# A change to a kernel

A Trainium2 kernel in raw Bass. Each change is traced through the code before it is run; then its result is given, and at the end why.

## The inputs

From the reference program:

~~~python
D_MODEL = 1024
BATCH = 1
SEQ = 256
DEPTH = 1
D_A = D_MODEL
K_A = 3
D_B = D_MODEL
K_B = 31
N_MEM = 256
N_HEADS = 4
HEAD_DIM = D_MODEL // N_HEADS
D_ATT = N_HEADS * HEAD_DIM
N_BRANCH = 3
D_FF = 2816
K_F = 3
EPS = 1e-6
IN_SPLITS = (3 * D_A, 3 * D_A + 2 * D_B, 3 * D_A + 2 * D_B + D_ATT)
D_IN = 3 * D_A + 2 * D_B + D_ATT + N_BRANCH * D_MODEL
DEPTH_2 = 2
GRID_W = 64
HEAD_DIM_2 = 64
Q_BLOCK = 128
ROPE_THETA = 10000.0
A_HEADS = 8
A_KV_HEADS = 2
B_HEADS = 8
B_Q_RANK = 384
B_KV_RANK = 256
B_NOPE = 64
B_ROPE = 32
B_V = 64
C_HEADS = 16
C_WIN_ROWS = 8
C_WIN_COLS = 16
D_FF_2 = 4 * D_MODEL
A_Q = A_HEADS * HEAD_DIM_2
A_KV = A_KV_HEADS * HEAD_DIM_2
EVEN_SPLITS = (A_Q, A_Q + A_KV, A_Q + 2 * A_KV, A_Q + 2 * A_KV + B_Q_RANK,
               A_Q + 2 * A_KV + B_Q_RANK + B_KV_RANK)
EVEN_IN = A_Q + 2 * A_KV + B_Q_RANK + B_KV_RANK + B_ROPE
MIX_WIDTH = A_HEADS * HEAD_DIM_2 + B_HEADS * B_V
C_WIDTH = C_HEADS * HEAD_DIM_2
N_EVEN = (DEPTH_2 + 1) // 2
def setup_inputs(seed=0):
    out = dict(first_inputs(seed))
    for name, value in second_inputs(seed + 1).items():
        if name != "x":
            out[name + "_2"] = value
    return out
def setup_inputs(seed=0):
    import zlib
    import numpy as np
    out = dict(_drawn_inputs(seed))
    spreads = {}
    factors = {'norm_mem_g': 8.0,
     'b_gate': 8.0,
     'conv_b_bias': 3.004,
     'ln_b_g': 6.469,
     'ln_b_b': 6.22,
     'norm_ffn_g': 3.825,
     'norm_mix_2': 3.0,
     'ev_a_q_norm_2': 8.0,
     'ev_a_k_norm_2': 8.0,
     'ev_b_q_norm_2': 8.0,
     'ev_b_kv_norm_2': 8.0,
     'od_rpb_2': 5.035}
    for name, (base, spread) in spreads.items():
        noise = np.random.default_rng([zlib.crc32(name.encode()), seed]).standard_normal(out[name].shape)
        drawn = base * np.exp(spread * noise) if base else spread * noise
        out[name] = __import__('jax').numpy.asarray(drawn.astype(out[name].dtype))
    for name, factor in factors.items():
        out[name] = (out[name] * factor).astype(out[name].dtype)
    return out
~~~

## The kernel

This version passes the check below. Parts that the changes do not touch are left out, as marked.

~~~python
from contextlib import ExitStack
import concourse.bass as bass
from concourse import mybir
F32 = mybir.dt.float32
F32R = mybir.dt.float32r
ACT = mybir.ActivationFunctionType
ALU = mybir.AluOpType
AX = mybir.AxisListType
P = 128
S = 256
T = S // P
D = 1024
# ... lines 13 to 16 left out
BW = 512
# ... lines 18 to 25 left out
MEM_HEADS, MEM_HD = 4, 256
A_HEADS, A_KV, B_HEADS, HD = 8, 2, 8, 64
B_NOPE, B_ROPE = 64, 32
B_QK = B_NOPE + B_ROPE
B_Q_RANK, B_KV_RANK = 384, 256
EV_IN = 1440
Z_K, Z_V, Z_CQ, Z_CKV, Z_KR = 512, 640, 768, 1152, 1408
C_HEADS = 16
GRID_W = 64
RPB_H, RPB_W = 15, 31
FAR = 1.0e30
V_CONVB, V_CONVA, V_MIX, V_MEM, V_GATE, V_CBIAS, V_LNG, V_LNB, V_FFN = 0, 31, 34, 35, 36, 39, 40, 41, 42
# ... lines 38 to 43 left out
G_QK = G_F2A + 2 * FP
G_V, G_ODO = G_QK + 8, G_QK + 12
# ... lines 46 to 50 left out
PHASES = [
# ... lines 52 to 58 left out
    ("qk", {0: 2, 1: 2, 2: 2, 3: 2}), ("v", HIGH4), ("att3", HEADS16), ("od_out", HIGH4),
# ... lines 60 to 75 left out
def two_blocks(nc, d, out):
    with ExitStack() as ctx:
# ... lines 78 to 89 left out
        o_up = sb("o_up", [P, 4 * S], F32R)
        o_low = sb("o_low", [P, 4 * S], F32R)
        kreg = sb("kreg", [P, 2048])
        vreg = sb("vreg", [P, 2048])
        qreg = sb("qreg", [P, 2048])
        gates = sb("gates", [P, 3 * KD * S])
        merged = sb("merged", [P, KD * S])
        UP = K_B - 1 + S
# ... lines 98 to 104 left out
        ps = ctx.enter_context(nc.psum_tensor("ps", [P, 8, BW], F32))
# ... lines 106 to 124 left out
        v_tok = vreg[:, :].rearrange("p (t n) -> p t n", t=T)
# ... lines 126 to 130 left out
        kvb = qreg[:, :].rearrange("p (t n) -> p t n", t=T)
# ... lines 132 to 138 left out
        dumped = (o_up, o_low)
# ... lines 140 to 142 left out
        rpb = misc[:, 0:16 * 219].rearrange("p (h n) -> p h n", h=C_HEADS)
        bias = gates[:, 0:16 * 384].rearrange("p (h j k) -> p h j k", h=C_HEADS, j=6)
        prob = work[:, 512:2048].rearrange("p (b t n) -> p b t n", b=3, t=T)
        UNIT_Q, UNIT_K, UNIT_V, UNIT = 0, 512, 1024, 1536
# ... lines 147 to 169 left out
        qk_hi, qk_lo, v_hi, v_lo, v_zero = sem("qk_hi"), sem("qk_lo"), sem("v_hi"), sem("v_lo"), sem("v_zero")
# ... lines 171 to 177 left out
        norm_sum, ln_dg, ln_bc = sem("norm_sum"), sem("ln_dg"), sem("ln_bc")
        h_sq, h_ss, h_ms, h_r, h_n = sem("h_sq"), sem("h_ss"), sem("h_ms"), sem("h_r"), sem("h_n")
        l_sq, l_ms, l_r, l_x, l_tr, l_hi = sem("l_sq"), sem("l_ms"), sem("l_r"), sem("l_x"), sem("l_tr"), sem("l_hi")
        rope_a, rope_b, ev_tr, bias_step = sem("rope_a"), sem("rope_b"), sem("ev_tr"), sem("bias_step")
        out_done = sem("out_done")
        block = ctx.enter_context(nc.Block())
        def heads_mem():
            units = [dict(q=(qreg[:, BW * h:BW * h + BW], P, BW), k=(kreg[:, BW * h:BW * h + BW], P, BW),
                          v=v_tok[:, :, h * MEM_HD:(h + 1) * MEM_HD], rows=(slice(0, P),),
                          chunks=(((0, 0), (S, S)),)) for h in range(MEM_HEADS)]
            return units
        def heads_even():
            both = (slice(0, HD), slice(HD, P))
            units = [dict(q=(qT_a[:, S * c:S * c + S], P, S), k=(kT_a, P, S),
                          v=z[:, :, Z_V:Z_V + P].rearrange("p t (h n) -> p t h n", h=2), rows=both,
                          chunks=(((0, 0),), ((0, 0),))) for c in range(A_HEADS // 2)]
            for unit in units[2:]:
                unit["same_keys"] = True
            rows = (slice(0, B_QK),) * 2
            units += [dict(q=(kreg[0:B_QK, BW * c:BW * c + BW], B_QK, BW), k=(vreg[0:B_QK, BW * c:BW * c + BW], B_QK, BW),
                           v=kvb.rearrange("p t (h n) -> p t h n", h=B_HEADS)[:, :, 2 * c:2 * c + 2, HD:P], rows=rows,
                           chunks=(((0, 0),), ((S, S),))) for c in range(B_HEADS // 2)]
# ... lines 200 to 208 stand in the diff
            "att3": (heads_odd(), 2, 12, 20, True, 2),
        }
        HEADS, PAIRS = 16, 8
        OUT = {"att2": G_EVO, "att3": G_ODO}
        O_BASE = {"att2": 4, "att3": 12}
        WEIGHTS_HI = {"att2": {7: G_EVO + 3, 11: G_F2A}, "att3": {1: G_ODO + 2, 7: G_ODO + 3, 11: G_F2B}}
        WEIGHTS_LO_POOL = {"att2": {0: G_EVO + 1, 4: G_EVO + 2}, "att3": {4: G_ODO + 2, 9: G_ODO + 3, 13: G_F2B}}
        WEIGHTS_LO_DVE = {"att2": {10: G_EVO + 3, 14: G_F2A}, "att3": {}}
        def shared_side(name, u):
            return name == "att2" and u in (2, 3)
        def values_ready(name, u):
            return {"att1": u + 1, "att2": 5 + u - (1 if u == 2 else 2 if u > 2 else 0), "att3": 11 + u}[name]
# ... lines 221 to 231 stand in the diff
                return part[:, UNIT_V:UNIT_V + T * 256].rearrange("p (t h n) -> p t h n", t=T, h=4)[:, :, 0:3:2, 0:HD]
            return qk, (unit["v"], v_place(hi_part), v_place(lo_part))
        @block.sync
        def _(sp):
            x_rows = d["x"].rearrange("(t p) n -> p t n", p=P)
            for t in range(T):
                sp.dma_start(x[:, t, :], x_rows[:, t, :]).then_inc(x_in[t], 16)
            def load(g, src, kk, i=0):
                n = src.shape[-1]
                if g >= R or not isinstance(i, int):
                    sp.wait_ge(lo_ready[g % R], g // R + i)
                sp.dma_start(raw[:, g % R, 0:kk * n].rearrange("p (k n) -> p k n", k=kk),
                             src).then_inc(raw_in[g % R], 16)
            def cols(w, c0):
                return d[w].rearrange("(k p) n -> p k n", p=P)[:, :, bass.ds(c0, 256)]
            def rows(w, k0, kk):
                return d[w].rearrange("(k p) n -> p k n", p=P)[:, bass.ds(k0, kk), :]
            for j, c0 in enumerate((3 * D, 4 * D, 5 * D)):
                load(G_UGQ + j, cols("w_in", c0), KD)
            with sp.Fori(1, 4) as i:
                for j, c0 in enumerate((3 * D, 4 * D, 5 * D)):
                    load(G_UGQ + j, cols("w_in", c0 + 256 * i), KD, i)
# ... lines 254 to 266 left out
            for i in range(4):
                load(G_WO + i, rows("w_o", 2 * i, 2), 2)
            load(G_FFN1, cols("w_up", 0), KD)
            load(G_FFN1 + 1, cols("w_up", D_FF), KD)
            with sp.Fori(0, FG - 1) as i:
                load(G_FFN1 + 2, cols("w_up", 256 * i + 256), KD, i)
                load(G_FFN1 + 3, cols("w_up", D_FF + 256 * i + 256), KD, i)
                load(G_FFN1 + 4, rows("w_down", 2 * i, 2), 2, i)
            load(G_EV - 1, rows("w_down", 2 * FG - 2, 2), 2)
            for i in range(8):
                load(G_EV + i, rows("ev_w_in", i, 1), 1)
            for i in range(3):
                load(G_UQ + i, rows("uq", i, 1), 1)
            load(G_UKV, rows("ukv", 0, 2), 2)
            for i in range(4):
                load(G_EVO + i, rows("ev_w_out", 2 * i, 2), 2)
            def ffn2(g0, up, down):
                load(g0, cols(up, 0), KD)
                with sp.Fori(0, (FP - 1) // 3) as i:
                    for j in range(3):
                        load(g0 + 1 + 2 * j, cols(up, 768 * i + 256 * (j + 1)), KD, 2 * i)
                        load(g0 + 2 + 2 * j, rows(down, 6 * i + 2 * j, 2), 2, 2 * i)
                load(g0 + 2 * FP - 1, rows(down, 2 * FP - 2, 2), 2)
# ... lines 290 to 295 left out
            for i in range(4):
                load(G_V + i, d["od_w_qkv"].rearrange("(k p) n -> p k n", p=P)[:, 2 * i:2 * i + 2, 2 * D:3 * D], 2)
            for i in range(4):
                load(G_ODO + i, rows("od_w_out", 2 * i, 2), 2)
# ... lines 300 to 306 left out
        def _(pool):
# ... lines 308 to 325 left out
            def lower(places):
                for src, up, low in places:
                    last = nc.gpsimd.tensor_tensor(out=low, in0=src, in1=up.bitcast(F32), op=ALU.subtract)
# ... lines 329 to 337 left out
            def lo(g, i=0):
                pool.wait_ge(hi_ready, g + 1 + R * i)
                nc.gpsimd.tensor_tensor(out=wlo[:, g % R, :], in0=raw[:, g % R, :], in1=whi[:, g % R, :].bitcast(F32),
                                        op=ALU.subtract).then_inc(lo_ready[g % R], 1)
            def attention(name):
                units, H, u0, n0, biased, k = ATT[name]
                for part, u in (("qk", 0), ("v", 0), ("qk", 1), ("qk", 2), ("v", 1), ("qk", 3), ("v", 2), ("v", 3)):
                    pool.wait_ge(qk_hi if part == "qk" else v_hi, u + 1)
                    qk, v = unit_parts(u, units[u], H)
                    if part == "qk":
                        lower(qk).then_inc(qk_lo, 1)
                    else:
                        lower([v]).then_inc(v_lo, 1)
                    if part == "qk" and u == 3:
# ... lines 352 to 354 left out
            def woven_heads(name):
                units, H, u0, n0, biased, k = ATT[name]
                def queries_keys(u):
                    pool.wait_ge(qk_hi, u0 + u + 1)
                    lower(unit_parts(u, units[u], H)[0]).then_inc(qk_lo, 1)
                def values(u):
# ... lines 361 to 364 left out
                    elif name == "att3":
                        for b in (4, 6):
                            pool.wait_ge(bank_read[b], USES["v"][b] + 1)
                    src, up, low = unit_parts(u, units[u], H)[1]
                    nc.gpsimd.tensor_copy(up, src).then_inc(v_hi, 1)
                    pool.wait_ge(v_hi, values_ready(name, u))
                    lower([(src, up, low)]).then_inc(v_lo, 1)
                pieces = []
                queries_keys(0)
                queries_keys(1)
                values(0)
                values(1)
                for i in range(HEADS):
# ... lines 378 to 384 left out
                    if i % 2 == 0 and u + 2 < PAIRS:
                        queries_keys(u + 2)
# ... lines 387 to 391 left out
            for c in CONV_POOL:
                pool.wait_ge(glu, 2 + c // 2)
                dst = conv[:, c * S:(c + 1) * S]
                for k in range(K_B):
                    src, w = misc[:, c * UP + k:c * UP + k + S], gain(V_CONVB + k, c)
                    if k == 0:
                        nc.gpsimd.tensor_scalar(dst, src, w, gain(V_CBIAS, c), ALU.mult, ALU.add).then_inc(pool_tap, 1)
                    else:
                        tap = work[:, S * (k % 2):S * (k % 2) + S]
                        nc.gpsimd.tensor_scalar(tap, src, w, None, ALU.mult).then_inc(pool_mul, 1)
# ... lines 402 to 427 left out
            for half in range(2):
                src = bass.AP(d["rpb_rev"].tensor, (5 - half) * RPB_W + 15 - 63,
                              [[1, GRID_W], [RPB_H * RPB_W, C_HEADS], [1, 219]])
                pool.dma_start(rpb[64 * half:64 * half + 64], src).then_inc(rpb_in, 16)
            pool.wait_ge(rpb_in, 32)
            steps = 0
            for h in range(C_HEADS):
# ... lines 435 to 448 left out
            woven_heads("att3")
# ... lines 450 to 452 left out
        def _(act):
            def hi(g, i=0):
                if isinstance(i, int):
                    g, i = g + R * i, 0
                    if g >= G_END:
                        return
                act.wait_ge(raw_in[g % R], 16 * (g // R + 1) + 16 * i)
                if g >= R:
                    act.wait_ge(slot_used, g - R + 1 + R * i)
                nc.scalar.activation(whi[:, g % R, :], raw[:, g % R, :], ACT.Copy).then_inc(hi_ready, 1)
            def squares(name, src, ready=None):
                n = NORMS.index(name)
                for b in range(2 * T):
# ... lines 466 to 469 left out
                    last = nc.scalar.activation(dumped[t][:, half], src[:, t, half], ACT.Square,
# ... lines 471 to 479 left out
            def square_of_rows(name, t, m, dump=None):
                c = T * NORMS.index(name) + t
                half = slice(BW * m, BW * m + BW)
                rows = dumped[t][:, half] if dump is None else dump[:, D * t + BW * m:D * t + BW * m + BW]
                last = nc.scalar.activation(rows, x[:, t, half], ACT.Square, accum_out=ss[:, c, m:m + 1])
# ... lines 485 to 498 left out
            def split_upper(unit_places):
                for src, upper, _lower in unit_places:
                    last = nc.scalar.activation(upper, src, ACT.Copy)
                return last
            def queries_keys(name, u):
                units, H, u0, n0, biased, k = ATT[name]
                if u >= 2:
                    act.wait_ge(at_s, n0 + H * (u - 1))
                split_upper(unit_parts(u, units[u], H)[0]).then_inc(qk_hi, 1)
            def values(name, u):
                units, H, u0, n0, biased, k = ATT[name]
                if u >= 2:
                    act.wait_ge(at_v, n0 + H * (u - 1))
                split_upper([unit_parts(u, units[u], H)[1]]).then_inc(v_hi, 1)
            def zeros_beside_values(parts):
                for part in parts:
                    gap = part[:, UNIT_V:UNIT_V + T * 256].rearrange("p (t n) -> p t n", t=T)[:, :, HD:P]
                    nc.scalar.activation(gap, ident[:, :].rearrange("p (t n) -> p t n", t=T), ACT.Copy,
                                         scale=0.0).then_inc(v_zero, 1)
# ... lines 518 to 525 left out
            def exponentials(name, i):
                units, H, u0, n0, biased, k = ATT[name]
                act.wait_ge(at_nm, n0 + i + 1)
                for t in range(T):
                    src = bsc[:, i % 2, t, :] if biased else bank(i % 2, t * S, t * S + S)
                    last = nc.scalar.activation(bank(i % 2, t * S, t * S + S), src, ACT.Exp,
                                                bias=att_nmax[:, 2 * (i % 2) + t:2 * (i % 2) + t + 1],
                                                scale=-1.0 if biased else 1.0,
                                                accum_out=att_sum[:, 16 * t + i:16 * t + i + 1])
                last.then_inc(at_e, 1)
            def attention(name):
                units, H, u0, n0, biased, k = ATT[name]
                N = len(units)
                for i in range(N + 3):
                    n = n0 + i
                    if i < N:
                        exponentials(name, i)
                    if 2 <= i < N + 2:
                        act.wait_ge(at_t, n - 1)
                        if i >= 4:
                            act.wait_ge(at_v, n - 3)
                        nc.scalar.activation(unit_hi[i % 2][:, PT], bank(2 + i % 2), ACT.Copy).then_inc(at_h, 1)
                    if i == 1:
                        queries_keys(name, 3)
                    if i >= 4 and i - 2 < N:
                        values(name, i - 2)
                act.wait_ge(at_v, n0 + N)
                for b in range(4):
                    nc.scalar.activation(p_hi[:, BW * b:BW * (b + 1)], bank(4 + b), ACT.Copy).then_inc(o_hi, 1)
            def woven_heads(name, late=None):
                units, H, u0, n0, biased, k = ATT[name]
                def output_upper(u):
                    act.wait_ge(at_v, n0 + 2 * u + 2)
                    if u >= 4:
                        act.wait_ge(slot_used, OUT[name] + (u - 4) // 2 + 1)
                    nc.scalar.activation(o_up[:, S * u:S * u + S] if u < 4 else o_up[:, S * (u - 4):S * (u - 4) + S],
                                         bank(3, 0, S), ACT.Copy).then_inc(o_hi, 1)
# ... lines 563 to 577 stand in the diff
                        if i - at in (0, 2):
                            hi_half(g, (i - at) // 2)
                    if i + 2 < HEADS:
                        exponentials(name, i + 2)
                output_upper(PAIRS - 1)
                hi(OUT[name] + 5)
            act.dma_start(vec_rows, d["vecs"]).then_inc(vec_in, 16)
            act.dma_start(mem_rows, d["mem"].rearrange("(t p) n -> p t n", p=P)).then_inc(mem_in, 16)
            squares("n_mix", x, lambda b: act.wait_ge(x_in[b // 2], 16))
            act.wait_ge(vec_tr, 1)
            nc.scalar.activation(vec[:, :], bank(0, 0, KD * NV), ACT.Copy).then_inc(bank_read[0], 1)
            act.wait_ge(bank_read[0], 1)
            norm_upper("n_mix", p_hi)
            hi(0)
            hi(1)
            hi(2)
            squares("n_mem", mem_rows, lambda b: act.wait_ge(mem_in, 16))
            U = USES["ugq"]
            with act.Fori(0, 4) as i:
                hi(G_UGQ + 3, i)
                act.wait_ge(slot_used, G_UGQ + 2 + 3 * i)
                act.wait_ge(glu, i + 1)
# ... lines 600 to 602 left out
                nc.scalar.activation(qreg[:, bass.ds(BW * i, BW)], bank(2), ACT.Copy,
# ... lines 604 to 608 left out
            for i in range(4):
                act.wait_ge(slot_used, G_KV + i + 1)
                nc.scalar.activation(kreg[:, BW * i:BW * (i + 1)], bank(i % 3), ACT.Copy).then_inc(bank_read[i % 3], 1)
                hi(G_KV + i + 3)
            for i in range(4):
                if i == 3:
                    act.wait_ge(slot_used, G_KV + 8)
                    for b in range(4):
                        nc.scalar.activation(v_tok[:, b // 2, BW * (b % 2):BW * (b % 2) + BW], bank(3 + b),
# ... lines 618 to 638 left out
            queries_keys("att1", 0)
# ... lines 640 to 643 left out
            queries_keys("att1", 1)
            queries_keys("att1", 2)
# ... lines 646 to 755 left out
            for i in range(11):
# ... lines 757 to 762 left out
                else:
                    reg = kreg if i < 7 else vreg
                    dst = reg[0:B_QK, BW * ((i - 3) % 4):BW * ((i - 3) % 4) + BW]
                src = ps[0:B_QK, b, :] if i > 2 else bank(b, 0, n)
                by = HD ** -0.5 if i < 2 else B_QK ** -0.5 if 2 < i < 7 else 1.0
                nc.scalar.activation(dst, src, ACT.Copy, scale=by).then_inc(bank_read[b], 1)
                if i == 2:
# ... lines 770 to 772 left out
                    queries_keys("att2", 0)
                    queries_keys("att2", 1)
            woven_heads("att2")
            after_residual("ev_out", 4, "n_ffn2a", "n_ffn2a", kreg)
            hi(G_EVO + 6)
            def group(k, n, slot, up, i=0):
                act.wait_ge(slot_used, up + 1 + 6 * i)
                if FP * k + n > 0:
                    act.wait_ge(f2_sq, FP * k + n + 3 * i)
                nc.scalar.activation(work[:, 0:BW], bank(slot), ACT.Relu).then_inc(f2_r, 1)
                hi(up + 3, 2 * i)
                act.wait_ge(f2_sq, FP * k + n + 1 + 3 * i)
                nc.scalar.activation(q_hi[:, BW * slot:BW * slot + BW], work[:, 1024:1536], ACT.Copy).then_inc(f2_hi, 1)
            def ffn2(k, g0):
                group(k, 0, 0, g0)
                def three(i):
                    for j in range(3):
                        group(k, 1 + j, (1 + j) % 3, g0 + 1 + 2 * j, i)
                        hi(g0 + 5 + 2 * j, 2 * i)
                with act.Fori(0, (FP - 1) // 3 - 1) as i:
                    three(i)
                three((FP - 1) // 3 - 1)
            ffn2(0, G_F2A)
            after_residual("ffn2a", 4, "n_mix2b", "n_mix2b")
            hi(G_QK + 2)
            rows_of_roots("rb_qk", 4)
            for i in range(8):
                hi(G_QK + i + 3)
            zeros_beside_values((q_hi, q_lo))
# ... lines 802 to 815 stand in the diff
                zeros_beside_values((p_hi, p_lo))
                for b in range(4, 8):
                    act.wait_ge(bank_read[b], USES["v"][b] + 1)
            woven_heads("att3", after_values)
            after_residual("od_out", 4, "n_ffn2b", "n_ffn2b", kreg)
            hi(G_ODO + 6)
            ffn2(1, G_F2B)
            after_residual("ffn2b", 4, "fin2", None)
        @block.vector
        def _(dve):
            def lo(g, i=0):
                if isinstance(i, int):
                    g, i = g + R * i, 0
                    if g >= G_END:
                        return
                dve.wait_ge(hi_ready, g + 1 + R * i)
                nc.vector.tensor_tensor(wlo[:, g % R, :], raw[:, g % R, :], whi[:, g % R, :].bitcast(F32),
                                        ALU.subtract).then_inc(lo_ready[g % R], 1)
            def mean_square(n, t):
                c = T * n + t
                dve.wait_ge(norm_sq, c + 1)
                nc.vector.tensor_tensor(sm[:, c:c + 1], ss[:, c, 0:1], ss[:, c, 1:2], ALU.add).then_inc(norm_sum, 1)
# ... lines 838 to 840 left out
            def normalise(name, src, with_stats=True):
# ... lines 842 to 845 left out
                for t in range(T):
                    dve.wait_ge(norm_r, T * POW_NORMS.index(name) + t + 1)
                    nc.vector.tensor_scalar(xn[:, t, :], src[:, t, :], rr[:, T * n + t:T * n + t + 1], None,
                                            ALU.mult).then_inc(norm_xn, 1)
            def norm_lower(name, hi_part, lo_part):
                m = TNORMS.index(name)
                for c in range(KD):
                    dve.wait_ge(norm_hi, KD * m + c // 2 * 2 + 2)
                    nc.vector.scalar_tensor_tensor(
                        out=lo_part[:, c * S:(c + 1) * S], in0=bank(c // 2, c % 2 * S, c % 2 * S + S),
                        scalar=gain(TGAIN[m], c), in1=hi_part[:, c * S:(c + 1) * S].bitcast(F32),
                        op0=ALU.mult, op1=ALU.subtract).then_inc(bank_read[c // 2] if c % 2 else norm_lo, 1)
            def residual(k, b0, g_next, squared_root=None):
                for n, (t, m) in enumerate(RESIDUAL_ORDER):
# ... lines 860 to 863 left out
                    rows, b = x[:, t, BW * m:BW * m + BW], b0 + t + 2 * m
                    if squared_root is None:
                        nc.vector.tensor_tensor(rows, rows, bank(b), ALU.add).then_inc(bank_read[b], 1)
                    else:
                        c = T * NORMS.index(squared_root) + t
                        nc.vector.scalar_tensor_tensor(out=rows, in0=bank(b), scalar=rr[:, c:c + 1], in1=rows,
# ... lines 870 to 885 left out
            def maxima(name, i):
                units, H, u0, n0, biased, k = ATT[name]
                dve.wait_ge(at_s, n0 + i + 1)
                both = ps[:, i % 2, :].rearrange("p (t n) -> p t n", t=T)
                pair = slice(2 * (i % 2), 2 * (i % 2) + 2)
                if biased:
                    for t in range(T):
                        last = nc.vector.tensor_tensor_reduce(
                            out=bsc[:, i % 2, t, :], in0=both[:, t, :],
# ... lines 895 to 898 left out
                else:
                    nc.vector.tensor_reduce(out=att_nmax[:, pair], in_=both, axis=AX.X, op=ALU.max,
# ... lines 901 to 912 left out
            def rows_lower(name, i, b):
                dve.wait_ge(at_h, ATT[name][3] + i + 1)
                nc.vector.tensor_tensor(unit_lo[i % 2][:, PT], bank(b), unit_hi[i % 2][:, PT].bitcast(F32),
                                        ALU.subtract).then_inc(bank_read[b], 1)
            def attention(name):
                N = len(ATT[name][0])
                for i in range(N + 3):
# ... lines 920 to 923 left out
                    if i >= 3:
                        rows_lower(name, i - 3, 2 + (i - 3) % 2)
                    layer_norm_scales(i)
                for b in range(4):
                    dve.wait_ge(o_hi, b + 1)
                    nc.vector.tensor_tensor(p_lo[:, BW * b:BW * (b + 1)], bank(4 + b),
                                            p_hi[:, BW * b:BW * (b + 1)].bitcast(F32),
                                            ALU.subtract).then_inc(bank_read[4 + b], 1)
            def lo_half(g, n):
                if n == 0:
                    dve.wait_ge(hi_ready, g + 1)
                part = slice(1024 * n, 1024 * n + 1024)
                last = nc.vector.tensor_tensor(wlo[:, g % R, part], raw[:, g % R, part],
                                               whi[:, g % R, part].bitcast(F32), ALU.subtract)
                if n:
                    last.then_inc(lo_ready[g % R], 1)
            def woven_heads(name):
                def output_lower(u):
                    at = slice(S * (u % 4), S * (u % 4) + S)
                    dve.wait_ge(o_hi, O_BASE[name] + u + 1)
                    nc.vector.tensor_tensor(o_low[:, at], bank(3, 0, S), o_up[:, at].bitcast(F32),
                                            ALU.subtract).then_inc(bank_read[3], 1)
                if name == "att3":
# ... lines 947 to 959 stand in the diff
                        if i - at in (0, 1):
                            lo_half(g, i - at)
                output_lower(PAIRS - 1)
            dve.wait_ge(bank_read[0], 1)
            by_row = vec.rearrange("p (c n) -> p n c", n=NV)
            nc.vector.tensor_tensor(by_row[:, V_FIN, :], by_row[:, V_FIN, :], by_row[:, V_MIX2, :],
                                    ALU.mult).then_inc(vec_fin, 1)
            normalise("n_mix", x)
            norm_lower("n_mix", p_hi, p_lo)
            lo(0)
            lo(1)
            lo(2)
            acc = [bank(7, 0, S), bank(7, S, 2 * S)]
            TAPS = K_B + 1
            def conv_part(n, part):
                c, base = CONV_DVE[n], TAPS * n
                if part == 0:
                    dve.wait_ge(glu, 2 + c // 2)
                for k in (range(0, 8), range(8, 16), range(16, 24), range(24, K_B))[part]:
                    src, w = misc[:, c * UP + k:c * UP + k + S], gain(V_CONVB + k, c)
                    if k < 2:
                        if base and k == 0:
                            dve.wait_ge(conv_tap, base)
                        nc.vector.tensor_scalar(acc[k], src, w, None, ALU.mult).then_inc(conv_tap, 1)
                    else:
                        dve.wait_ge(conv_tap, base + k - 1)
                        dst = conv[:, c * S:(c + 1) * S] if k == K_B - 2 else acc[k % 2]
                        nc.vector.scalar_tensor_tensor(out=dst, in0=src, scalar=w, in1=acc[k % 2],
# ... lines 988 to 993 left out
            def ugq(i, parts=()):
# ... lines 995 to 1001 left out
                for n, part in parts[:1]:
                    conv_part(n, part)
                lo(G_UGQ + 5, i)
                for n, part in parts[1:]:
# ... lines 1006 to 1017 left out
            def branch_a(i):
# ... lines 1019 to 1025 left out
                for m in range(2 * K_A):
                    b, k = m % 2, K_A - 1 - m // 2
                    src = gcv[:, b, k:k + S]
                    w = vec[:, bass.ds(2 * NV * i + b * NV + V_CONVA + k, 1)]
                    dst = ca[:, b * S:(b + 1) * S]
                    if m < 2:
                        nc.vector.tensor_scalar(dst, src, w, None, ALU.mult).then_inc(ca_step, 1)
                    else:
                        dve.wait_ge(ca_step, 2 * K_A * i + m)
                        nc.vector.scalar_tensor_tensor(out=dst, in0=src, scalar=w, in1=dst, op0=ALU.mult,
# ... lines 1036 to 1303 left out
                def three(i, last=False):
                    for j in range(3):
                        group(k, 1 + j, (1 + j) % 3, g0 + 1 + 2 * j, i)
                        if not (last and j == 2):
                            lo(g0 + 5 + 2 * j, 2 * i)
                with dve.Fori(0, (FP - 1) // 3 - 1) as i:
                    three(i)
                three((FP - 1) // 3 - 1, True)
            ffn2(0, G_F2A)
            dve.wait_ge(f2_rr, 1)
            residual(3, 4, G_QK, "n_ffn2a")
            norm_lower("n_mix2b", p_hi, p_lo)
            mean_squares("n_mix2b")
            roots_beside("n_mix2b")
            lo(G_QK + 2)
            dve.wait_ge(bank_read[4], USES["rb_qk"][4] + 1)
            beside = rb.unsqueeze(1).to_broadcast([P, 2, S])
            for i in range(8):
                dve.wait_ge(slot_used, G_QK + i + 1)
                reg = qreg if i < 4 else kreg
                nc.vector.scalar_tensor_tensor(
                    out=reg[:, BW * (i % 4):BW * (i % 4) + BW].rearrange("p (h n) -> p h n", h=2),
# ... lines 1326 to 1332 stand in the diff
            norm_lower("n_ffn2b", p_hi, p_lo)
            squared_roots("n_ffn2b")
            lo(G_ODO + 6)
            ffn2(1, G_F2B)
            dve.wait_ge(f2_rr, 2)
            residual(5, 4, G_END, "n_ffn2b")
            mean_squares("fin2")
            final_norm("fin2", 1)
        @block.tensor
        def _(pe):
            def three_passes(dst, w_at, x_at, weights_first, first, last):
                (wh, wl), (xh, xl) = w_at, x_at
                for n, (w, a) in enumerate(((wh, xh), (wh, xl), (wl, xh))):
                    lhs, rhs = (w, a) if weights_first else (a, w)
                    ins = nc.tensor.matmul(dst, lhs, rhs, start=first and n == 0, stop=last and n == 2)
                return ins
            def to_channels(g, b, pair, i=0, after=None, low=0):
                pe.wait_ge(lo_ready[g % R], g // R + 1 + i)
                r = g % R
                for h in range(2):
                    for k in range(KD):
                        if after and h == 0:
# ... lines 1355 to 1360 left out
                        at = slice(256 * k + P * h, 256 * k + P * h + P)
                        ins = three_passes(bank(b, S * h, S * h + S), (whi[:, r, at], wlo[:, r, at]),
                                           [a[:, S * k:S * k + S] for a in pair], True, k == 0, k == KD - 1)
                ins.then_inc(slot_used, 1)
            def to_residual(g, pair, k0, b0, first, last, i=0):
                pe.wait_ge(lo_ready[g % R], g // R + 1 + i)
                r = g % R
                for t, m in RESIDUAL_ORDER:
                    for k in range(2):
                        at, c0 = S * (k0 + k) + P * t, D * k + BW * m
                        ins = three_passes(bank(b0 + t + 2 * m), (whi[:, r, c0:c0 + BW], wlo[:, r, c0:c0 + BW]),
                                           [a[:, at:at + P] for a in pair], False, first and k == 0, last and k == 1)
# ... lines 1373 to 1375 left out
            def to_rows(g, tiles, pair, k0, b0, nb, n, first, last, i=0):
                pe.wait_ge(lo_ready[g % R], g // R + 1 + i)
                r = g % R
                for t in range(T):
                    for k in range(tiles):
                        at = S * (k0 + k) + P * t
                        for m in range(nb):
                            c0 = k * nb * n + m * n
                            ins = three_passes(bank(b0 + nb * t + m, 0, n), (whi[:, r, c0:c0 + n], wlo[:, r, c0:c0 + n]),
                                               [a[:, at:at + P] for a in pair], False,
# ... lines 1386 to 1410 left out
                        if c % 2:
                            last.then_inc(norm_tr, 1)
            def rows_of_roots(phase, n, b):
                free(b, USES[phase][b])
                pe.wait_ge(rb_dg, n)
                for t in range(T):
                    last = nc.tensor.matmul(bank(b, P * t, P * t + P), mean_w[:, :], rb_diag[:, P * t:P * t + P],
                                            start=True, stop=True)
                last.then_inc(rb_mm, 1)
            def ready_low(phase):
                for b in range(4):
                    free(b, USES[phase][b] + 1)
            def parts_product(dst, left, right, first, last):
                (lh, ll), (rh, rl) = left, right
                for n, (a, b) in enumerate(((lh, rh), (lh, rl), (ll, rh))):
                    ins = nc.tensor.matmul(dst, a, b, start=first and n == 0, stop=last and n == 2)
                return ins
            def scores(name, i):
                units, H, u0, n0, biased, k = ATT[name]
                u, h = i // H, i % H
                pe.wait_ge(qk_lo, u0 + u + 1)
                if i < 2:
# ... lines 1433 to 1443 stand in the diff
            def rows_transposed(name, i, b, uses):
                n = ATT[name][3] + i
                free(b, uses)
                pe.wait_ge(at_p, n + 1)
                for m in range(2):
                    for t in range(T):
                        ins = nc.tensor.transpose(bank(b, S * m + P * t, S * m + P * t + P),
                                                  prob[:, i % 3, t, P * m:P * m + P], ident[:, :])
                ins.then_inc(at_t, 1)
            def attention(name):
                units, H, u0, n0, biased, k = ATT[name]
                N = len(units)
                for i in range(2, N + 4):
                    if i < N:
                        scores(name, i)
                    if i < N + 2:
                        rows_transposed(name, i - 2, 2 + i % 2, USES[name][2 + i % 2] + (i - 2) // 2)
                    if i >= 4:
                        u, b = i - 4, 2 + i % 2
                        if i == 4:
                            for high in range(4, 8):
                                free(high, USES[name][high])
                        pe.wait_ge(v_lo, values_ready(name, u))
                        free(b, USES[name][b] + u // 2 + 1)
                        if u == MEM_HEADS - 1:
                            pe.wait_ge(ln_ms, 1)
                        for j in range(2):
                            at = S * (2 * u + j)
                            for m in range(2):
                                v0, p0 = UNIT_V + S * m + P * j, UNIT + S * m
                                ins = parts_product(
                                    bank(4 + at // BW, at % BW, at % BW + S),
                                    [a[:, v0:v0 + P] for a in unit_sides(u, H)],
                                    [a[u % 2][:, p0:p0 + S] for a in (unit_hi, unit_lo)], m == 0, m == 1)
                        ins.then_inc(at_v, 1)
                    if i == 2:
                        pe.wait_ge(ln_sq, 1)
                        for t in range(T):
                            for c in range(KD):
                                last = nc.tensor.matmul(bank(7, t, t + 1), ln_sqs[:, S * c + P * t:S * c + P * t + P],
                                                        mean_w[:, 0:1], start=c == 0, stop=c == KD - 1)
                        last.then_inc(ln_var, 1)
            def woven_heads(name):
# ... lines 1487 to 1494 stand in the diff
                    for m in range(2):
                        v0, p0 = UNIT_V + S * m + HD * h, UNIT + S * m
                        ins = parts_product(bank(3, 0, S), [a[:, v0:v0 + P] for a in unit_sides(u, H)],
                                            [a[i % 2][:, p0:p0 + S] for a in (unit_hi, unit_lo)],
                                            h == 0 and m == 0, h == 1 and m == 1)
                    ins.then_inc(at_v, 1)
                def half_of_output(u, half):
                    g = OUT[name] + u // 2
                    r, at0 = g % R, D * (u % 2)
                    if u == 0 and half == 0:
                        for b in range(4, 8):
                            free(b, USES["ev_out" if name == "att2" else "od_out"][b])
                    if half == 0:
                        pe.wait_ge(lo_ready[r], g // R + 1)
                        free(3, USES[name][3] + u + 1)
                    for t, m in RESIDUAL_ORDER[2 * half:2 * half + 2]:
                        rows, c0 = S * (u % 4) + P * t, at0 + BW * m
                        ins = three_passes(bank(4 + t + 2 * m), (whi[:, r, c0:c0 + BW], wlo[:, r, c0:c0 + BW]),
                                           [a[:, rows:rows + P] for a in (o_up, o_low)], False, u == 0, u == PAIRS - 1)
                        if u == PAIRS - 1 and (t, m) != RESIDUAL_ORDER[3]:
                            ins.then_inc(rows_done, 1)
                    if half and u % 2:
# ... lines 1517 to 1621 left out
            for i in range(KD):
# ... lines 1623 to 1628 left out
                for t in range(T):
                    for m in range(3):
                        if i == 0:
                            free(EV_BANKS[t][m], USES["ev_in"][EV_BANKS[t][m]])
                        at, c0 = S * i + P * t, 480 * m
                        ins = three_passes(bank(EV_BANKS[t][m], 0, 480), (whi[:, r, c0:c0 + 480], wlo[:, r, c0:c0 + 480]),
                                           [a[:, at:at + P] for a in p_pair], False, i == 0, i == KD - 1)
# ... lines 1636 to 1652 left out
            for i in range(11):
# ... lines 1654 to 1657 left out
                for c in range(1 if i == 2 else 2):
                    for t in range(T):
                        at = slice(S * c + P * t, S * c + P * t + P)
                        if i < 2:
                            src = qrot[:, t, P * (2 * i + c):P * (2 * i + c) + P]
                        elif i == 2:
                            src = z[:, t, Z_K:Z_V]
                        else:
                            h = 2 * ((i - 3) % 4) + c
                            src = (qb if i < 7 else kf)[:, t, B_QK * h:B_QK * h + B_QK]
                        dst = ps[:, b, at] if i < 3 else ps[0:B_QK, b, at]
                        last = nc.tensor.transpose(dst, src, ident[:, :])
# ... lines 1670 to 1694 left out
            for i in range(8):
                free(i % 4, USES["qk"][i % 4] + i // 4)
# ... lines 1697 to 1701 left out
            for i in range(4):
                if i == 3:
                    scores("att3", 0)
                    scores("att3", 1)
                to_rows(G_V + i, 2, p_pair, 2 * i, 4, 2, BW, i == 0, i == 3)
            woven_heads("att3")
            transpose_sum("n_ffn2b", "od_out", 4)
            ffn2("ffn2b", 1, G_F2B, "n_ffn2b")
def rope_table():
# ... lines 1711 to 1713 left out
    parts = []
    for width in (HD // 2, B_ROPE // 2):
# ... lines 1716 to 1718 left out
        parts += [cos[0], cos[0], cos[1], cos[1], -sin[0], sin[0], -sin[1], sin[1]]
    return np.ascontiguousarray(np.concatenate(parts, axis=1).astype(np.float32))
def kernel(**inputs):
# ... lines 1722 to 1725 left out
    rows = [a["conv_b_w"][0], a["conv_a_w"][0], a["norm_mix_g"], a["norm_mem_g"], a["b_gate"].reshape(3, D),
# ... lines 1727 to 1732 left out
    data = {
        "x": a["x"][0], "mem": a["mem"][0], "vecs": np.concatenate(rows, axis=0),
# ... lines 1735 to 1752 left out
~~~

## The check

Each version is built for the chip and then run in the instruction-level simulator with its race detector on. The run must end, and the outputs must be finite and agree with the reference within bounds. A version can fail by a data race, a semaphore race, a deadlock, NaN or inf, wrong values, a read of memory that it has not written, or a refusal by the build. The simulator fills memory that was never written with NaN and refuses most reads of bytes that still belong to an earlier tile. The race detector takes semaphore waits and drains, with what follows from them, as order. Queue order serves between TensorE's matmuls and transposes, except in the row-tile case below; on another engine it does not order a compute instruction's write after an earlier compute instruction's read, whatever the distance. It also counts as data races, when nothing orders them, two engines on one PSUM bank and 32-partition quadrant, reads included; two matmuls from different row tiles of one tiling mode into one bank and quadrant; and two Pool instructions in which different Q7 cores both read or both write the same 16 partitions, the cores being counted from each operand's start partition. A wait on an engine's compute instruction covers its earlier compute instructions. Most reads of SBUF or PSUM bytes last written under another tensor's name are refused, padding included.

## Change 1, to the kernel above

~~~diff
--- before.py
+++ after.py
@@ -200,9 +200,11 @@
             return units
         def heads_odd():
             both = (slice(0, HD), slice(HD, P))
-            return [dict(q=(qreg[:, S * c:S * c + S], P, S), k=(kreg[:, S * c:S * c + S], P, S),
-                         v=v_tok[:, :, P * c:P * c + P].rearrange("p t (h n) -> p t h n", h=2), rows=both,
-                         chunks=(((0, 0),), ((0, 0),))) for c in range(C_HEADS // 2)]
+            units = [dict(q=(qreg[:, S * c:S * c + S], P, S), k=(kreg[:, S * c:S * c + S], P, S),
+                          v=v_tok[:, :, P * c:P * c + P].rearrange("p t (h n) -> p t h n", h=2), rows=both,
+                          chunks=(((0, 0),), ((0, 0),))) for c in range(C_HEADS // 2)]
+            units[1]["beside_outputs"] = True
+            return units
         ATT = {
             "att1": (heads_mem(), 1, 0, 0, False, 0),
             "att2": (heads_even(), 2, 4, 4, False, 1),
@@ -221,11 +223,16 @@
         def unit_sides(u, H):
             side = (u + 2 - H) % 2
             return unit_hi[side], unit_lo[side]
+        def scores_sides(u, unit, H):
+            if "beside_outputs" in unit:
+                return (o_up, o_low), 2 * S, 3 * S
+            return unit_sides(u, H), UNIT_Q, UNIT_K
         def unit_parts(u, unit, H):
+            (hi_part, lo_part), q_at, k_at = scores_sides(u, unit, H)
+            qk = []
+            for at, (src, rows, n) in ((q_at, unit["q"]), (k_at, unit["k"]))[:1 if "same_keys" in unit else 2]:
+                qk.append((src, hi_part[0:rows, at:at + n], lo_part[0:rows, at:at + n]))
             hi_part, lo_part = unit_sides(u, H)
-            qk = []
-            for at, (src, rows, n) in ((UNIT_Q, unit["q"]), (UNIT_K, unit["k"]))[:1 if "same_keys" in unit else 2]:
-                qk.append((src, hi_part[0:rows, at:at + n], lo_part[0:rows, at:at + n]))
             def v_place(part):
                 if H == 1:
                     return part[:, UNIT_V:UNIT_V + T * S].rearrange("p (t n) -> p t n", t=T)
@@ -563,15 +570,16 @@
                 exponentials(name, 0)
                 if late:
                     late()
-                exponentials(name, 1)
+                else:
+                    exponentials(name, 1)
                 for i in range(HEADS):
                     n, u = n0 + i, i // 2
+                    if i % 2 == 0 and u:
+                        output_upper(u - 1)
                     act.wait_ge(at_t, n + 1)
                     if i >= 2:
                         act.wait_ge(at_v, n - 1)
                     nc.scalar.activation(unit_hi[i % 2][:, PT], bank(2), ACT.Copy).then_inc(at_h, 1)
-                    if i % 2 == 0 and u:
-                        output_upper(u - 1)
                     if i % 2 == 0 and u + 2 < PAIRS:
                         queries_keys(name, u + 2)
                     for at, g in WEIGHTS_HI[name].items():
@@ -802,14 +810,17 @@
             for b in range(4):
                 act.wait_ge(bank_read[b], USES["qk"][b] + 2)
             queries_keys("att3", 0)
-            for i in range(3):
-                hi(G_V + i + 3)
+            hi(G_V + 3)
+            queries_keys("att3", 1)
+            hi(G_V + 4)
             def after_values():
+                hi(G_V + 5)
                 act.wait_ge(slot_used, G_V + 4)
-                queries_keys("att3", 1)
                 r0 = T * NORMS.index("n_mix2b")
                 act.wait_ge(norm_r, T * POW_NORMS.index("n_mix2b") + T)
                 for b in (0, 2, 1, 3):
+                    if b == 1:
+                        exponentials("att3", 1)
                     nc.scalar.activation(v_tok[:, b // 2, BW * (b % 2):BW * (b % 2) + BW], bank(4 + b),
                                          ACT.Copy, scale=rr[:, r0 + b // 2:r0 + b // 2 + 1])\
                         .then_inc(bank_read[4 + b], 1)
@@ -947,13 +958,15 @@
                     dve.wait_ge(bias_step, 5 * C_HEADS)
                 maxima(name, 0)
                 divided(name, 0)
+                if name == "att3":
+                    lo(G_V + 5)
                 maxima(name, 1)
                 for i in range(HEADS):
                     if i + 1 < HEADS:
                         divided(name, i + 1)
-                    rows_lower(name, i, 2)
                     if i % 2 == 0 and i:
                         output_lower(i // 2 - 1)
+                    rows_lower(name, i, 2)
                     if i + 2 < HEADS:
                         maxima(name, i + 2)
                     for at, g in WEIGHTS_LO_DVE[name].items():
@@ -1326,7 +1339,7 @@
                     in0=ps[:, i % 4, :].rearrange("p (h n) -> p h n", h=2), scalar=-(HD ** -0.5) if i < 4 else 1.0,
                     in1=beside, op0=ALU.mult, op1=ALU.mult).then_inc(bank_read[i % 4], 1)
                 lo(G_QK + i + 3)
-            for i in range(3):
+            for i in range(2):
                 lo(G_V + i + 3)
             woven_heads("att3")
             residual(4, 4, G_ODO + 4)
@@ -1433,11 +1446,11 @@
                     free(i, USES[name][i])
                 else:
                     pe.wait_ge(at_p, n0 + i - 1)
-                parts = unit_sides(u, H)
+                parts, q_at, k_at = scores_sides(u, units[u], H)
                 rows, chunks = units[u]["rows"][h], units[u]["chunks"][h]
                 for t in range(T):
                     for j, (q0, k0) in enumerate(chunks):
-                        q0, k0 = UNIT_Q + q0 + P * t, UNIT_K + k0
+                        q0, k0 = q_at + q0 + P * t, k_at + k0
                         ins = parts_product(bank(i % 2, S * t, S * t + S), [a[rows, q0:q0 + P] for a in parts],
                                             [a[rows, k0:k0 + S] for a in parts], j == 0, j == len(chunks) - 1)
                 ins.then_inc(at_s, 1)
@@ -1487,8 +1500,8 @@
                 units, H, u0, n0, biased, k = ATT[name]
                 def head_times_values(i):
                     u, h = i // 2, i % 2
-                    if i == 0:
-                        pe.wait_ge(v_zero, 4 * k)
+                    if i in (0, 2):
+                        pe.wait_ge(v_zero, 4 * k - 2 + i)
                     pe.wait_ge(v_lo, values_ready(name, u))
                     free(2, USES[name][2] + i + 1)
                     free(3, USES[name][3] + u)
~~~

### Trace

**Step 1. Hunks in order.**
- `heads_odd`: flags att3 unit 1 `"beside_outputs"`.
- `scores_sides`/`unit_parts`: unit 1's Q goes to columns 2S:3S (512:768) and K to 3S:4S (768:1024) of `o_up`/`o_low`. Values stay in `unit_sides`.
- ACT `woven_heads`: `exponentials(name, 1)` runs only without `late`. `output_upper(u - 1)` moves ahead of the `at_t` wait and the `at_h` copy.
- ACT before att3: the order becomes qk 0, `hi(G_V+3)`, qk 1, `hi(G_V+4)`. `after_values` takes `hi(G_V+5)` and puts `exponentials("att3", 1)` between banks 6 and 5.
- DVE `woven_heads`: `lo(G_V+5)` comes after `divided(0)`; `output_lower` comes before `rows_lower`.
- DVE before att3: the V loop drops from 3 to 2 trips.
- PE `scores`: offsets come from `scores_sides`.
- PE `head_times_values`: `v_zero` waits are 4k-2 at i=0 and 4k at i=2.

**Step 2. Are the new places legal and wide enough?** `o_up` and `o_low` are `[P, 4 * S]`, 1024 columns, F32R; K ends at 1024 exactly. ACT writes `o_up` as rounded upper parts, and Pool writes `o_low` from SBUF sources, with no PSUM operand. `rows=both` gives partitions 0:64 and 64:128, fully written because the source has P rows. The same helper feeds ACT, Pool and PE, so their offsets agree. Both tensors keep their own names.

**Step 3. Who touched those bytes earlier?** `square_of_rows` for n_mix2b dumps into `dumped[t][:, BW*m...]`, so ACT wrote 512:1024 of both tensors. ACT then waits `bank_read[b], USES["qk"][b] + 2`. DVE gives those after `mean_squares("n_mix2b")`, whose `mean_square` waits on `norm_sq`. Pool's `o_low` write waits on `qk_hi` from ACT, which covers earlier ACT writes. The att2 output reads on PE precede ffn2 and the whole qk phase in PE order, and the same DVE counts carry that order on. Aliases made in the omitted lines cannot be checked.

**Step 4. Are sources ready for the early qk 1?** It reads `qreg` and `kreg` 256:512. The four `bank_read` waits at +2 cover all eight qk copies (i=0..7, two per bank). `p_hi` is no longer written by unit 1's queries and keys, which explains the removal of their dependence on `slot_used, G_V + 4`.

**Step 5. Can output writes overwrite unit 1 too early?** `output_upper(0)` and `(1)` write 0:512, disjoint from it. `output_upper(2)` writes 512:768 at i=6 after `at_v` reaches n0+6. Heads 2 and 3 must be scored before head 5's values product can exist: its probabilities follow in PE order and through DVE. PE's scores waited `qk_lo` for unit 1, so Pool's reads of `o_up` are finished as well. DVE's `output_lower(2)` waits on `o_hi`, which inherits this order. `output_upper(3)` at i=8 is later still. Ordered.

**Step 6. Unit 3 on the p side.** `queries_keys(name, 3)` waits `at_s, n0 + 4`. The V phase reads `p_pair` on PE before `woven_heads`; scores(2) and (3) come after it in order. The wait therefore also covers the V reads of `p_hi`, and Pool follows through `qk_hi`. Values of unit 1 still enter `p_hi` only after `bank_read[4]` and `[6]`, which ACT increments after `slot_used, G_V + 4`.

**Step 7. Weight order around G_V+5.** G_ODO = G_V+4, so G_V+5 is G_ODO+1. `hi_ready` still counts +3, +4, +5, then G_ODO+2 at i=3. DVE does lo +3 and +4, then +5 inside `woven_heads`; Pool does G_ODO+2 at i=4. No group is skipped or doubled. The value of R is in left-out lines; the +3 stride fits three slots. Then `hi(G_V+5)` needs PE to finish G_V+2, which is issued before scores(0).

**Step 8. Could the start of att3 lock?** PE issues scores(0) and scores(1), then the last V product, whose lo (G_V+3) DVE made before `woven_heads`. DVE: maxima(0) gives `at_nm` 1; ACT: exponentials(0) gives `at_e` 1 and then starts `late` with `hi(G_V+5)`. DVE: divided(0), then lo(G_V+5) on that hi, then maxima(1) on `at_s` n0+2. ACT: copies banks 4 and 6 after the V product, then exponentials(1) on `at_nm` n0+2. DVE needs nothing from the bank copies to deliver that. No cycle. Head 1 is exponentiated exactly once in att3, and the `else` keeps it for att2.

**Step 9. Does the early `output_upper` lock ACT?** For i=2 it waits `at_v` n0+2, which is head 1's product. That needs `rows_lower(1)`, which needs `at_h` of head 1, issued at i=1. DVE at i=2 runs divided(3), on an exponential issued at the end of ACT's i=1, then output_lower(0) on `o_hi`, then rows_lower(2). ACT delivers `o_hi` before head 2's `at_h`, matching this. At i=14 the same holds with head 13. It would lock if PE issued transpose i+1 before product i-1. With one bank 2 for transposes that is an unlikely lag, yet the loop body is left out, so this remains a residual risk.

**Step 10. PSUM sharing after the move.** ACT and DVE read bank 3 one after another via `o_hi`. PE's next group there waits `free(3, USES[name][3] + u)`. `rows_lower` stays on bank 2 after `at_h`. Exponentials(1) uses bank 1 while banks 4 to 7 are copied; PE rewrites bank 1 only after `at_p`.

**Step 11. Weaker `v_zero`.** In att3, 4 from att2 plus the q pair gives 6, right for head 0 on side 0; 8 covers the p pair for head 2. In att2 the order of zero fills is hidden. Even so, product 0 waits `free(2, ...+1)`: rows_lower(0) waited `at_h`, and that wait covers every earlier ACT instruction, both zero pairs included if they were issued before the loop. One engine's compute instructions make all increments, so no semaphore race follows.

**Step 12. Weighing.** No printed line yields a fault. The riskiest access is unit 1's Q/K in `o_up`/`o_low`, closed against later overwrites by `act.wait_ge(at_v, n0 + 2 * u + 2)` at u=2. What remains is the hidden PE loop order and possible hidden aliases. The forecast is a pass.

Verdict before the run: it passes the check (chance of passing: 85 in 100).

### Result

The version passed the check.

## Why change 1 passed

A near version deadlocked:

~~~text
DeadlockException: Deadlock detected!
simulate(): machine quiescent with 18 timeline(s) still parked — deadlock:
  Core 0: ACT waits for DVE, DVE waits for ACT.
  The program has branches, so an instruction said to be still to come may never run.
  Core 0: ACT is stuck at I-2375 (Activation, kernel.py:538): at_nm (Sem154) is 20 and must be >= 21. DVE I-9748 (ISA, kernel.py:904) would add 1, but comes 5 instructions after I-4117, where DVE is stuck; 15 more instructions would add to it.
  Core 0: DVE is stuck at I-4117 (TensorTensor, kernel.py:843): hi_ready (Sem1
~~~

From that version to this one:

~~~diff
--- before.py
+++ after.py
@@ -959,4 +959,6 @@
                 maxima(name, 0)
                 divided(name, 0)
+                if name == "att3":
+                    lo(G_V + 5)
                 maxima(name, 1)
                 for i in range(HEADS):
@@ -1338,5 +1340,5 @@
                     in1=beside, op0=ALU.mult, op1=ALU.mult).then_inc(bank_read[i % 4], 1)
                 lo(G_QK + i + 3)
-            for i in range(3):
+            for i in range(2):
                 lo(G_V + i + 3)
             woven_heads("att3")
~~~

ACT's `hi(G_V + 5)` now sits in `after_values`, which runs after `exponentials("att3", 0)`. That call waits `at_nm` at n0 + 0 + 1 = 21, a count that DVE adds in `maxima(name, 0)`.

The line that keeps this sound is `lo(G_V + 5)` under `if name == "att3":`. It comes after `maxima(name, 0)` and `divided(name, 0)`, with `for i in range(2):` ahead of `woven_heads("att3")`. DVE has therefore released ACT before it waits `hi_ready` at G_V + 6.

The near version kept `range(3)`, so its third trip waited for that `hi_ready` before any att3 maximum. Its message shows ACT at `at_nm` 20 needing 21, and DVE at a TensorTensor on `hi_ready`. The message is cut before the `hi_ready` value; G_V + 6 is likely, and follows from the moved call.

The rule comes from the code: each engine's stream is in order, so a wait placed ahead of the increment that its own setter needs closes a cycle. The message confirms it.

In the passing version `maxima(name, 1)` needs only `at_s`, whose scores PE issues before the last V product, so the later `lo` does not block them.

The trace in hindsight. The forecast was right. Step 8 decided it: it ran maxima(0), exponentials(0), `hi(G_V+5)` and `lo(G_V+5)` in the order that breaks the cycle. It did not spell out that a third early trip would close it.

Recounted: 20 + 1 = 21 for `at_nm`; `v_zero` 6 and 8; `at_v` n0 + 6 at i=6.

Step 7 rests on R = 3, which is not printed. Step 3 rests on n_mix2b's dump choice and on hidden aliases, step 9 on PE's hidden loop order, and step 11 on hidden zero fills.

The pass settles step 9's lock doubt and, for the simulator's race and memory checks, the alias doubt. It settles nothing about a chip.

To carry over. When one half of a paired weight step (`hi` on ACT) moves behind a wait on another engine, check that the matching half (`lo` on DVE) also stands after the instruction that satisfies that wait. Write out both streams in order with the semaphore counts.
